# A change to a kernel

A Trainium2 kernel in Tile for eight cores. Each change is traced through the code before it is run; then its result is given, and at the end why.

## The inputs

From the reference program:

~~~python
D_MODEL = 2048
BATCH = 1
SEQ = 256
DEPTH = 1
DEC_BATCH = 1
DEC_SEQ = 256
PAST_LEN = 128
D_MIX = D_MODEL
W_RG = D_MIX // 2
RG_BLOCKS = 4
RG_BS = W_RG // RG_BLOCKS
RG_C = 8.0
CONV_W = 4
CONV_LEFT = 2
GLA_HEADS = 4
GLA_DV = (D_MIX - W_RG) // GLA_HEADS
GLA_DK = GLA_DV // 2
GK_RANK = 16
GATE_NORM = 16.0
CHUNK = 64
D_FF = 4 * D_MODEL
EPS = 1e-6
QK_W = GLA_HEADS * GLA_DK
V_W = GLA_HEADS * GLA_DV
P_IN = 2 * W_RG + 2 * QK_W + 2 * V_W + 2 * GK_RANK
kernel_name = 'hymba_style_rglru_gla_encoder'
_drawn_inputs = setup_float32
def setup_float32(seed: int = 0) -> dict:
    key = jax.random.key(0)
    ks = jax.random.split(key, 32)
    f32 = jnp.float32
    def nrm(k, shape, scale):
        return scale * jax.random.normal(k, shape, f32)
    def gain(k, n):
        return 1.0 + 0.05 * jax.random.normal(k, (DEPTH, n), f32)
    def lam(k):
        u = jax.random.uniform(k, (DEPTH, W_RG), f32, 0.9, 0.999)
        sg = u ** (1.0 / RG_C)
        return jnp.log(sg) - jnp.log1p(-sg)
    return {
        'x_prompt': jax.random.normal(ks[0], (BATCH, SEQ, D_MODEL), f32),
        'x_sample': jax.random.normal(ks[1], (DEC_BATCH, DEC_SEQ, D_MODEL), f32),
        'norm_mix_pre': gain(ks[2], D_MODEL),
        'w_in': nrm(ks[3], (DEPTH, D_MODEL, P_IN), D_MODEL ** -0.5),
        'rg_conv_w': nrm(ks[4], (DEPTH, CONV_W, W_RG), CONV_W ** -0.5),
        'rg_conv_b': nrm(ks[5], (DEPTH, W_RG), 0.02),
        'rg_a_w_fwd': nrm(ks[6], (DEPTH, RG_BLOCKS, RG_BS, RG_BS), RG_BS ** -0.5),
        'rg_a_b_fwd': nrm(ks[7], (DEPTH, W_RG), 0.02),
        'rg_i_w_fwd': nrm(ks[8], (DEPTH, RG_BLOCKS, RG_BS, RG_BS), RG_BS ** -0.5),
        'rg_i_b_fwd': nrm(ks[9], (DEPTH, W_RG), 0.02),
        'rg_lambda_fwd': lam(ks[10]),
        'rg_a_w_bwd': nrm(ks[11], (DEPTH, RG_BLOCKS, RG_BS, RG_BS), RG_BS ** -0.5),
        'rg_a_b_bwd': nrm(ks[12], (DEPTH, W_RG), 0.02),
        'rg_i_w_bwd': nrm(ks[13], (DEPTH, RG_BLOCKS, RG_BS, RG_BS), RG_BS ** -0.5),
        'rg_i_b_bwd': nrm(ks[14], (DEPTH, W_RG), 0.02),
        'rg_lambda_bwd': lam(ks[15]),
        'gla_gk_w_fwd': nrm(ks[16], (DEPTH, GK_RANK, QK_W), GK_RANK ** -0.5),
        'gla_gk_b_fwd': nrm(ks[17], (DEPTH, QK_W), 0.1),
        'gla_gk_w_bwd': nrm(ks[18], (DEPTH, GK_RANK, QK_W), GK_RANK ** -0.5),
        'gla_gk_b_bwd': nrm(ks[19], (DEPTH, QK_W), 0.1),
        'gla_norm': gain(ks[20], GLA_DV),
        'w_out': nrm(ks[21], (DEPTH, D_MIX, D_MODEL), D_MIX ** -0.5),
        'norm_mix_post': gain(ks[22], D_MODEL),
        'norm_ffn_pre': gain(ks[23], D_MODEL),
        'w_up': nrm(ks[24], (DEPTH, D_MODEL, D_FF), D_MODEL ** -0.5),
        'w_down': nrm(ks[25], (DEPTH, D_FF, D_MODEL), D_FF ** -0.5),
        'norm_ffn_post': gain(ks[26], D_MODEL),
    }
def setup_float32(seed=0):
    import zlib
    import numpy as np
    out = dict(_drawn_inputs(seed))
    spreads = {}
    factors = {'rg_a_b_fwd': 40.523,
     'rg_i_b_fwd': 23.885,
     'rg_a_b_bwd': 42.371,
     'rg_i_b_bwd': 21.993,
     'gla_gk_b_fwd': 3.536,
     'gla_gk_b_bwd': 3.623}
    for name, (base, spread) in spreads.items():
        noise = np.random.default_rng([zlib.crc32(name.encode()), seed]).standard_normal(out[name].shape)
        drawn = base * np.exp(spread * noise) if base else spread * noise
        out[name] = __import__('jax').numpy.asarray(drawn.astype(out[name].dtype))
    for name, factor in factors.items():
        out[name] = (out[name] * factor).astype(out[name].dtype)
    return out
def setup_inputs():
    return {k: jnp.asarray(v).astype(jnp.bfloat16) for k, v in setup_float32(0).items()}
~~~

## The kernel

This version passes the check below.

~~~python
from contextlib import ExitStack
import ml_dtypes
import numpy as np
import concourse.bass as bass
from concourse import mybir
F32 = mybir.dt.float32
BF = mybir.dt.bfloat16
ACT = mybir.ActivationFunctionType
OP = mybir.AluOpType
G8 = [list(range(8))]
D = 2048
EPS = 1e-6
NB = ("core_a", "core_b")
ALL = ("core_a", "core_b", "hbm")
def input_shard_spec():
    s = {
        "rg_conv_w": (None, None, NB),
        "rg_conv_b": (None, NB),
        "gla_gk_w_fwd": (None, None, NB),
        "gla_gk_w_bwd": (None, None, NB),
        "gla_gk_b_fwd": (None, NB),
        "gla_gk_b_bwd": (None, NB),
        "w_up": (None, None, ALL),
        "w_down": (None, ALL, None),
    }
    for d in ("fwd", "bwd"):
        s["rg_a_w_" + d] = (None, NB, None, None)
        s["rg_i_w_" + d] = (None, NB, None, None)
        s["rg_a_b_" + d] = (None, NB)
        s["rg_i_b_" + d] = (None, NB)
        s["rg_lambda_" + d] = (None, NB)
    return s
def _consts():
    ident = np.eye(128, dtype=np.float32)
    z = np.zeros((128, 136), np.float32)
    za = np.zeros((128, 132), np.float32)
    for p in range(128):
        r, t = p // 16, p % 16
        z[p, t * 8 + 7] = 1
        za[p, (r % 2) * 64 + t * 4 + 3] = 1
    mx = np.ones((128, 128), np.float32)
    my = np.zeros((128, 64), np.float32)
    for j in range(128):
        for i in range(128):
            if j // 64 == i // 64:
                mx[j, i] = 1.0 if i >= j else 0.0
        for i in range(64):
            my[j, i] = 1.0 if i <= j % 64 else 0.0
    i = np.arange(128)
    bs4 = (i[:, None] // 4 == i[None, :] // 4).astype(np.float32)
    bs8 = (i[:, None] // 8 == i[None, :] // 8).astype(np.float32)
    return np.concatenate([ident, mx, my, z, za, bs4, bs8], 1).astype(ml_dtypes.bfloat16)
def kernel(tc, ins, outs):
    nc = tc.nc
    V, S, P, T, Q = nc.vector, nc.scalar, nc.gpsimd, nc.tensor, nc.sync
    pid = nc.partition_id()
    n256 = (pid // 2) * 256
    n128 = (pid // 2) * 128
    s_id = pid & 1
    xs = [ins["x_prompt"], ins["x_sample"]]
    cm_d = nc.inline_tensor(_consts(), name="c_cm")
    ET = mybir.EngineType
    with tc.sbuf_pool(name="sb", bufs=1) as pool, tc.sbuf_pool(name="wk", bufs=2) as wk, \
            tc.psum_pool(name="pm", bufs=5) as pm, tc.psum_pool(name="pt", bufs=2) as pt, \
            tc.psum_pool(name="ps", bufs=1) as ps, \
            tc.manual_schedule(engines={ET.PE, ET.Activation, ET.DVE, ET.Pool, ET.SP}):
        def sb(shape, dt, name, tag=None):
            return pool.tile(shape, dt, name=name, tag=tag or name)
        def mm_tile():
            return pm.tile([128, 512], F32, name="mm")
        prm_r = [sb([12, 128], BF, "prm_r%d" % i) for i in range(2)]
        r0 = 0
        prm_ops = []
        def prow_load(ap, n):
            nonlocal r0
            prm_ops.append((r0, n, ap))
            r0 += n
            return r0 - n
        def rows(nm):
            return ins[nm][0].rearrange("(m c) -> m c", c=128)
        i_cw = prow_load(ins["rg_conv_w"][0].rearrange("j (m c) -> (j m) c", c=128), 8)
        i_cb = prow_load(rows("rg_conv_b"), 2)
        i_gkb, i_ab, i_lam = [], [], []
        for d in ("fwd", "bwd"):
            i_gkb.append(prow_load(rows("gla_gk_b_" + d), 1))
        for d in ("fwd", "bwd"):
            i_ab.append(prow_load(rows("rg_a_b_" + d), 2))
            prow_load(rows("rg_i_b_" + d), 2)
        for d in ("fwd", "bwd"):
            i_lam.append(prow_load(rows("rg_lambda_" + d), 2))
        assert r0 == 24
        idt = sb([128, 128], BF, "idt")
        P.dma_start(out=idt[:], in_=cm_d[:, 0:128])
        cmb = sb([128, 844], BF, "cmb")
        ident, maskX, maskY = idt[:], cmb[:, 128:256], cmb[:, 256:320]
        Z, ZA = cmb[:, 320:456], cmb[:, 456:588]
        w_in = ins["w_in"][0].rearrange("(k p) c -> p k c", p=128)
        def win(off, n, name, eng=Q, split=1):
            t = sb([128, 16, n], BF, name)
            for i in range(split):
                ks = slice(i * 16 // split, (i + 1) * 16 // split)
                eng.dma_start(out=t[:, ks], in_=w_in[:, ks, off])
            return t
        w_lr = win(slice(5120, 5152), 32, "w_lr", S)
        gkw = sb([32, 2, 128], BF, "gkw")
        V.memset(gkw[:], 0.0)
        prow = sb([16, 128], BF, "prow")
        P.dma_start(out=prow[:], in_=ins["norm_mix_pre"][0].rearrange("(r c) -> r c", c=128))
        P.dma_start(out=gkw[0:16, 0, :], in_=ins["gla_gk_w_fwd"][0])
        P.dma_start(out=gkw[16:32, 1, :], in_=ins["gla_gk_w_bwd"][0])
        for i, (a, n, ap) in enumerate(prm_ops):
            (S if i < 3 else P).dma_start(out=prm_r[a // 12][a % 12:a % 12 + n, :], in_=ap)
        rgw = [sb([128, 2, 256], BF, "rgw%d" % i) for i in range(4)]
        def load_rgw(i):
            nm = "rg_%s_w_%s" % (("a", "i")[i % 2], ("fwd", "bwd")[i // 2])
            Q.dma_start(out=rgw[i][:], in_=ins[nm][0, 0].rearrange("(k p) c -> p k c", p=128))
        x_sb = sb([128, 2, D], BF, "x_sb")
        def load_x(s):
            for a in range(2):
                Q.dma_start(out=x_sb[:, a, :], in_=xs[s][0, a * 128:(a + 1) * 128, :], cond=(s_id == s))
        load_x(0)
        load_x(1)
        w_rx = win(bass.ds(n256, 256), 256, "w_rx", S, 2)
        prow2 = sb([18, 128], BF, "prow2")
        Q.dma_start(out=prow2[0:16, :], in_=rows("norm_ffn_pre"))
        Q.dma_start(out=prow2[16:18, :], in_=rows("gla_norm"))
        w_qk = sb([128, 2, 16, 128], BF, "w_q")
        Q.dma_start(out=w_qk[:, 0], in_=w_in[:, :, bass.ds(n128 + 2048, 128)])
        for i in range(4):
            load_rgw(i)
        wpost = sb([128, 512], BF, "wpost")
        wfin = sb([128, 256], BF, "wfin")
        wpost8 = sb([128, 256], BF, "wpost8")
        xres = sb([128, 512], BF, "xres")
        xres8 = sb([128, 2, 256], BF, "xres8")
        def load_post(t, name, j):
            w = ins[name][0:1, :].rearrange("o (j f) -> o j f", j=j).to_broadcast([128 // j, j, D // j])
            Q.dma_start(out=t[:], in_=w)
        def load_xres(s):
            Q.dma_start(out=xres[s * 64:s * 64 + 64, :],
                        in_=xs[s][0, bass.ds(pid * 32, 16), :].rearrange("t (j f) -> (t j) f", j=4))
            Q.dma_start(out=xres8[:, s, :],
                        in_=xs[s][0, bass.ds(pid * 32 + 16, 16), :].rearrange("t (j f) -> (t j) f", j=8))
        w_gt = win(bass.ds(n256 + 1024, 256), 256, "w_gt", Q, 2)
        Q.dma_start(out=w_qk[:, 1], in_=w_in[:, :, bass.ds(n128 + 2560, 128)])
        w_q, w_k = w_qk[:, 0], w_qk[:, 1]
        w_g = win(bass.ds(n256 + 4096, 256), 256, "w_g")
        w_v = win(bass.ds(n256 + 3072, 256), 256, "w_v")
        load_post(wpost, "norm_mix_post", 4)
        Q.dma_start(out=cmb[:, 128:844], in_=cm_d[:, 128:844])
        w_o = sb([128, 4, D], BF, "w_o")
        wod = ins["w_out"][0]
        load_xres(0)
        for h in range(2):
            Q.dma_start(out=w_o[:, 2 * h:2 * h + 2, :],
                        in_=wod[bass.ds(n256 + 1024 * h, 256), :].rearrange("(k p) c -> p k c", p=128))
            if h == 0:
                load_xres(1)
                load_post(wpost8, "norm_mix_post", 8)
        w_u = sb([128, 16, 1024], BF, "w_u")
        wud = ins["w_up"][0].rearrange("(k p) c -> p k c", p=128)
        def load_wu(eng, c, k0=0, k1=16):
            eng.dma_start(out=w_u[:, k0:k1, c * 256:(c + 1) * 256], in_=wud[:, k0:k1, c * 256:(c + 1) * 256])
        load_wu(Q, 0)
        load_wu(Q, 1, 0, 8)
        epsb = sb([128, 1], F32, "epsb")
        V.memset(epsb[:], EPS)
        oneb = sb([128, 1], F32, "oneb")
        V.memset(oneb[:], 16.0 + 2.0 ** -19)
        dum = sb([128, 1], F32, "dum")
        S.activation(dum[:], epsb[:], ACT.Abs_reciprocal_sqrt)
        onesf = sb([128, 128], F32, "onesf")
        V.memset(onesf[:], 1.0)
        onesb = sb([128, 128], BF, "onesb")
        V.memset(onesb[:], 1.0)
        ones1 = sb([128, 256], F32, "ones1")
        V.memset(ones1[:], 1.0)
        PC = sb([128, 2, 257], F32, "PC")
        V.memset(PC[:, :, 0:1], 0.0)
        xp = sb([128, 2, 259], BF, "xp")
        V.memset(xp[:, :, 0:2], 0.0)
        V.memset(xp[:, :, 258:259], 0.0)
        warm = wk.tile([128, D], BF, name="part")
        V.memset(warm[:, 0:512], 0.0)
        pw = pt.tile([128, 512], F32, name="tp")
        def warm_up(n):
            for _ in range(n):
                T.matmul(pw[:], warm[:, 0:128], warm[:, 0:512], start=True, stop=True)
        warm_up(4)
        identf = sb([128, 128], F32, "identf")
        V.tensor_copy(identf[:], ident)
        wpT = sb([128, 16], F32, "wpT")
        t0 = ps.tile([128, 16], BF, name="small")
        T.transpose(t0[:], prow[:], ident[0:16, 0:16])
        V.tensor_copy(wpT[:], t0[:])
        warm_up(4)
        xT = sb([128, 16, 256], BF, "xT")
        ss = sb([128, 4], F32, "ss")
        sqj = sb([128, 1024], BF, "sqj", tag="og")
        pl = pt.tile([128, 2, 32], F32, name="tp")
        def squares(a, i):
            S.activation(sqj[:], x_sb[:, a, i * 1024:(i + 1) * 1024], ACT.Square,
                         accum_out=ss[:, 2 * i + a:2 * i + a + 1])
        for a in range(2):
            ts = slice(a * 128, (a + 1) * 128)
            for k0, n, E in (((0, 4, V), (4, 4, V), (8, 4, V), (12, 4, S)),
                             ((0, 4, V), (4, 4, V), (8, 4, S), (12, 2, V), (14, 2, S)))[a]:
                tps = pm.tile([128, 4, 128], BF, name="mm")
                for k in range(n):
                    T.transpose(tps[:, k, :], x_sb[:, a, (k0 + k) * 128:(k0 + k + 1) * 128], ident)
                if E is S:
                    for k in range(n):
                        S.activation(xT[:, k0 + k, ts], tps[:, k, :], ACT.Copy, scale=wpT[:, k0 + k:k0 + k + 1])
                else:
                    V.tensor_tensor(xT[:, k0:k0 + n, ts], tps[:, 0:n, :],
                                    wpT[:, k0:k0 + n].unsqueeze(2).to_broadcast([128, n, 128]), OP.mult)
        def lr_mm(a):
            ts = slice(a * 128, (a + 1) * 128)
            for k in range(16):
                T.matmul(pl[:, a, :], xT[:, k, ts], w_lr[:, k, :], start=(k == 0), stop=(k == 15))
        def proj(w, m0, m, ps_out):
            for k in range(16):
                T.matmul(ps_out, w[:, k, m0:m0 + m], xT[:, k, :], start=(k == 0), stop=(k == 15))
        def half(m):
            return slice(m * 256, (m + 1) * 256)
        px = [mm_tile() for _ in range(2)]
        def rx(a, kb, m, ks=None):
            for k in ks or range(kb * 8, kb * 8 + 8):
                T.matmul(px[m][:, a * 128:(a + 1) * 128], w_rx[:, k, m * 128:(m + 1) * 128], xT[:, k, a * 128:(a + 1) * 128],
                         start=(k == 0), stop=(k == 15))
        lr_mm(0)
        for m in range(2):
            rx(0, 0, m)
        lr_mm(1)
        for a in range(2):
            squares(a, 0)
        junk = wk.tile([128, D], BF, name="part")
        for a in range(2):
            xh = x_sb[:, a, 1024:2048]
            V.tensor_tensor_reduce(junk[:, a * 1024:(a + 1) * 1024], xh, xh, 1.0, 0.0, OP.mult, OP.add, ss[:, 2 + a:3 + a])
        V.tensor_tensor(ss[:, 0:2], ss[:, 0:2], ss[:, 2:4], OP.add)
        rt = sb([128, 2], F32, "rt")
        S.activation(rt[:], ss[:, 0:2], ACT.Abs_reciprocal_sqrt, bias=epsb[:], scale=1.0 / D)
        lrs = sb([128, 2, 32], BF, "lrs")
        for a in range(2):
            S.activation(lrs[:, a, :], pl[:, a, :], ACT.Copy, scale=rt[:, a:a + 1])
        S.activation(dum[:], epsb[:], ACT.Exp)
        prm = sb([128, 24], F32, "prm")
        def prm_load(i):
            t1 = ps.tile([128, 12], BF, name="small")
            T.transpose(t1[:], prm_r[i][:], ident[0:12, 0:12])
            V.tensor_copy(prm[:, i * 12:i * 12 + 12], t1[:])
        prm_load(0)
        rbp = ps.tile([128, 256], F32, name="small")
        lrT = sb([32, 256], BF, "lrT")
        tlr = pt.tile([32, 256], BF, name="tp")
        rth = sb([128, 2, 2], BF, "rth")
        V.tensor_copy(rth[:, 0], rt[:])
        V.tensor_tensor(rth[:, 1], rt[:], rth[:, 0], OP.subtract)
        cdg = sb([128, 8, 128], BF, "cdg")
        for i in range(8):
            P.tensor_scalar(cdg[:, i, :], ident, prm[:, i_cw + i:i_cw + i + 1], None, OP.mult)
        for m in range(2):
            rx(0, 1, m)
        for kb in range(2):
            rx(1, kb, 0)
        rx(1, 0, 1, range(4))
        for a in range(2):
            for i in range(2):
                T.matmul(rbp[:, a * 128:(a + 1) * 128], rth[:, i, a:a + 1].to_broadcast([128, 128]), ident,
                         start=(i == 0), stop=(i == 1))
        rb = sb([128, 256], F32, "rb")
        for a in range(2):
            T.transpose(tlr[:, a * 128:(a + 1) * 128], lrs[:, a, :], ident)
        V.tensor_copy(lrT[:], tlr[:])
        V.tensor_copy(rb[:], rbp[:])
        rx(1, 0, 1, range(4, 16))
        V.tensor_tensor(xp[:, 0, 2:258], px[0][:, 0:256], rb[:], OP.mult)
        prm_load(1)
        pg = mm_tile()
        for d in range(2):
            T.matmul(pg[:, half(d)], gkw[:, d, :], lrT[:], start=True, stop=True)
        yb = sb([128, 516], F32, "yb")
        ya = sb([128, 516], F32, "ya")
        for d in range(2):
            V.tensor_scalar(yb[:, half(d)], pg[:, half(d)], prm[:, i_gkb[d]:i_gkb[d] + 1], None, OP.add)
        V.tensor_copy(yb[:, 512:516], prm[:, i_lam[0]:i_lam[0] + 4])
        S.activation(ya[:], yb[:], ACT.Abs)
        V.tensor_tensor(xp[:, 1, 2:258], px[1][:, 0:256], rb[:], OP.mult)
        hb_ = sb([128, 8], F32, "hb_")
        V.tensor_scalar(hb_[:], prm[:, i_ab[0]:i_ab[0] + 8], 0.5, None, OP.mult)
        S.activation(ya[:], ya[:], ACT.Exp, scale=-1.0)
        S.activation(ya[:], ya[:], ACT.Ln, bias=1.0)
        S.activation(dum[:], epsb[:], ACT.Exp)
        pq = mm_tile()
        proj(w_q, 0, 128, pq[:, 0:256])
        pc = mm_tile()
        xc = sb([128, 2, 256], BF, "xc")
        for m in range(2):
            for j in range(4):
                T.matmul(pc[:, half(m)], cdg[:, j * 2 + m, :], xp[:, m, j:j + 256], start=(j == 0), stop=(j == 3))
        qk = sb([128, 2, 256], F32, "qk")
        V.scalar_tensor_tensor(qk[:, 0, :], pq[:, 0:256], 128 ** -0.5, rb[:], OP.mult, OP.mult)
        for m in range(2):
            V.tensor_scalar(xc[:, m, :], pc[:, half(m)], prm[:, i_cb + m:i_cb + m + 1], None, OP.add)
        V.scalar_tensor_tensor(yb[:], yb[:], 0.0, ya[:], OP.min, OP.subtract)
        hc = sb([128, 4], F32, "hc")
        V.tensor_scalar(hc[:], yb[:, 512:516], 4.0, None, OP.mult)
        for d in range(2):
            V.tensor_tensor_scan(PC[:, d, 1:257], ones1[:], yb[:, half(d)], 0.0, OP.mult, OP.add)
        Rr = sb([128, 2, 2, 128], F32, "Rr")
        refs = PC[:, :, 64:193:128].unsqueeze(3).to_broadcast([128, 2, 2, 128])
        P.tensor_tensor(Rr[:, 0], PC[:, 0, 1:257].rearrange("p (b t) -> p b t", b=2), refs[:, 0], OP.subtract)
        P.tensor_tensor(Rr[:, 1], refs[:, 1], PC[:, 1, 0:256].rearrange("p (b t) -> p b t", b=2), OP.subtract)
        cx = sb([128, 2, 2], F32, "cx")
        V.tensor_tensor(cx[:], PC[:, :, 128:193:64], PC[:, :, 64:129:64], OP.subtract)
        gz = sb([128, 2, 256], BF, "gz")
        gw = sb([128, 2, 256], BF, "gw")
        pgt0 = mm_tile()
        proj(w_gt, 0, 128, pgt0[:, 0:256])
        V.scalar_tensor_tensor(gz[:, 0, :], pgt0[:, 0:256], -1.0, rb[:], OP.mult, OP.mult)
        rg_all = sb([128, 12, 256], F32, "rg_all")
        a_t, rs_t, ix_t = rg_all[:, 0:4], rg_all[:, 4:8], rg_all[:, 8:12]
        ths = []
        th_all = sb([128, 4, 2, 256], F32, "th_all", tag="hall0")
        for c in range(4):
            d, m = c // 2, c % 2
            pr = mm_tile()
            th = th_all[:, c]
            for g in range(2):
                for k in range(2):
                    T.matmul(pr[:, half(g)], rgw[d * 2 + g][:, k, m * 128:(m + 1) * 128], xc[:, k, :],
                             start=(k == 0), stop=(k == 1))
            for g in range(2):
                S.activation(th[:, g, :], pr[:, half(g)], ACT.Tanh, scale=0.5,
                             bias=hb_[:, d * 4 + g * 2 + m:d * 4 + g * 2 + m + 1])
            ths.append(th)
            V.scalar_tensor_tensor(ix_t[:, c], th[:, 1, :], 1.0, xc[:, m, :], OP.add, OP.mult)
        for c in range(4):
            S.activation(a_t[:, c], ths[c][:, 0, :], ACT.Exp, scale=hc[:, c:c + 1], bias=hc[:, c:c + 1])
            P.tensor_tensor(rs_t[:, c], a_t[:, c], a_t[:, c], OP.mult)
        pgt1 = mm_tile()
        proj(w_gt, 128, 128, pgt1[:, 0:256])
        V.scalar_tensor_tensor(gz[:, 1, :], pgt1[:, 0:256], -1.0, rb[:], OP.mult, OP.mult)
        V.tensor_tensor(gw[:], gz[:], gz[:], OP.mult)
        V.tensor_scalar(gw[:], gw[:], 0.044715, 1.0, OP.mult, OP.add)
        V.tensor_tensor(gw[:], gw[:], gz[:], OP.mult)
        EF_t = sb([128, 2, 2, 256], F32, "EF", tag="hall0")
        EF = [EF_t[:, i] for i in range(2)]
        FF = [sb([128, 2, 256], BF, "FF%d" % i) for i in range(2)]
        FX = [[sb([128, 128], BF, "FX%d%d" % (i, d)) for d in range(2)] for i in range(2)]
        for i in range(2):
            S.activation(EF[i], Rr[:].rearrange("p d b t -> p d (b t)"), ACT.Exp, scale=(1.0 - 2 * i) / 16)
        S.activation(cx[:], cx[:], ACT.Exp, scale=1.0 / 16)
        def factors(i, eng):
            eng.tensor_tensor(FF[i][:], qk[:, i, :].unsqueeze(1).to_broadcast([128, 2, 256]), EF[i], OP.mult)
            for d in range(2):
                blk = 1 - d if i == 0 else d
                eng.tensor_scalar(FX[i][d][:], FF[i][:, d, blk * 128:blk * 128 + 128], cx[:, d, blk:blk + 1], None, OP.mult)
        factors(0, P)
        S.activation(gw[:], gw[:], ACT.Tanh, scale=-0.7978845608028654)
        sz = sb([128, 2, 256], BF, "sz")
        st = sb([128, 2, 256], BF, "st")
        psgs = []
        for m in range(2):
            psg = mm_tile()
            proj(w_g, m * 128, 128, psg[:, 0:256])
            psgs.append(psg)
        hall = [sb([128, 4096], BF, "hall%d" % h, tag=("w_gt", "w_g")[h]) for h in range(2)]
        rcvm_t = sb([128, 2, D], BF, "rcvm", tag="w_rx")
        mid = ExitStack()
        cc = mid.enter_context(tc.collective(replica_groups=G8, shared_outs=[rcvm_t[:], hall[0][:], hall[1][:]], sems=11))
        V.tensor_tensor(sz[:, 0, :], psgs[0][:, 0:256], rb[:], OP.mult)
        S.activation(st[:, 0, :], sz[:, 0, :], ACT.Tanh, scale=0.5)
        for c in range(4):
            V.scalar_tensor_tensor(ix_t[:, c], rs_t[:, c], 1.0, ix_t[:, c], OP.subtract, OP.mult)
        V.scalar_tensor_tensor(gw[:], gw[:], 1.0, gz[:], OP.add, OP.mult)
        V.tensor_tensor(sz[:, 1, :], psgs[1][:, 0:256], rb[:], OP.mult)
        S.activation(st[:, 1, :], sz[:, 1, :], ACT.Tanh, scale=0.5)
        S.activation(dum[:], epsb[:], ACT.Abs_reciprocal_sqrt)
        for m in range(2):
            S.activation(rs_t[:, m::2], rs_t[:, m::2], ACT.Abs_reciprocal_sqrt, scale=-16.0, bias=oneb[:])
        bsum = sb([128, 128], F32, "bsum")
        V.tensor_copy(bsum[:], cmb[:, 588:716])
        bsum8 = sb([128, 128], F32, "bsum8")
        V.tensor_copy(bsum8[:], cmb[:, 716:844])
        prm2 = sb([128, 18], F32, "prm2")
        t2_ = ps.tile([128, 18], BF, name="small")
        T.transpose(t2_[:], prow2[:], ident[0:18, 0:18])
        V.tensor_copy(prm2[:], t2_[:])
        wfT = prm2[:, 0:16]
        gnh = sb([128, 2], F32, "gnh")
        V.tensor_scalar(gnh[:], prm2[:, 16:18], 0.5, None, OP.mult)
        pk = mm_tile()
        proj(w_k, 0, 128, pk[:, 0:256])
        V.scalar_tensor_tensor(st[:], st[:], 1.0, sz[:], OP.add, OP.mult)
        V.tensor_tensor(qk[:, 1, :], pk[:, 0:256], rb[:], OP.mult)
        factors(1, V)
        A = [sb([128, 256], BF, "A%d" % j) for j in range(2)]
        mm = lambda o, l, r: T.matmul(o, l, r, start=True, stop=True)
        def scores(blk):
            qF, kF, qB, kB = [FF[i][:, d, blk * 128:(blk + 1) * 128] for d, i in ((0, 0), (0, 1), (1, 0), (1, 1))]
            pa = pt.tile([128, 192], F32, name="tp")
            mm(pa[:, 64:128], kF, qF[:, 64:128])
            mm(pa[0:64, 0:64], kF[:, 0:64], qF[:, 0:64])
            mm(pa[64:128, 0:64], kB[:, 64:128], qB[:, 0:64])
            mm(pa[0:64, 128:192], kB[:, 0:64], qB[:, 0:64])
            mm(pa[64:128, 128:192], kB[:, 64:128], qB[:, 64:128])
            t2 = wk.tile([128, 64], BF, name="t2")
            dst = A[blk][:, blk * 128:(blk + 1) * 128]
            V.tensor_tensor(dst, pa[:, 0:128], maskX, OP.mult)
            V.tensor_tensor(t2[:], pa[:, 128:192], maskY, OP.mult)
            for h in range(2):
                dq = A[blk][h * 64:h * 64 + 64, blk * 128 + h * 64:blk * 128 + h * 64 + 64]
                V.tensor_tensor(dq, dq, t2[h * 64:h * 64 + 64, :], OP.add)
        vt = sb([128, 2, 256], BF, "vt")
        def vproj(a, n=1):
            w = 256 // n
            for i in range(n):
                pv = mm_tile()
                for k in range(16):
                    T.matmul(pv[:, 0:w], xT[:, k, a * 128:(a + 1) * 128], w_v[:, k, i * w:(i + 1) * w],
                             start=(k == 0), stop=(k == 15))
                S.activation(vt[:, a, i * w:(i + 1) * w], pv[:, 0:w], ACT.Copy, scale=rt[:, a:a + 1])
        us = {}
        def rg_u(d, m):
            c = d * 2 + m
            us[d, m] = wk.tile([128, 256], F32, name="u_", bufs=4)
            P.tensor_tensor(us[d, m][:], ix_t[:, c], rs_t[:, c], OP.mult)
        def rg_scan(m):
            for d in range(2):
                u, a_ = us[d, m], a_t[:, d * 2 + m]
                if d == 0:
                    V.tensor_tensor_scan(u[:], a_, u[:], 0.0, OP.mult, OP.add)
                else:
                    V.tensor_tensor_scan(u[:, ::-1], a_[:, ::-1], u[:, ::-1], 0.0, OP.mult, OP.add)
            hm = wk.tile([128, 256], F32, name="hsum")
            (P if m == 0 else V).tensor_tensor(hm[:], us[0, m][:], us[1, m][:], OP.add)
            return hm
        mixT = sb([128, 4, 2, 8, 16], BF, "mixT")
        def tok(ap):
            return ap.rearrange("p (s h t) -> p s h t", s=8, h=2)
        def mix(m, hm, h):
            V.tensor_tensor(mixT[:, m, h], tok(hm[:])[:, :, h, :], tok(gw[:, m, :])[:, :, h, :], OP.mult)
        for m in range(2):
            for d in range(2):
                rg_u(d, m)
        vproj(0)
        hm0 = rg_scan(0)
        scores(0)
        scores(1)
        for d in range(2):
            j, i = (0, 1) if d == 0 else (1, 0)
            pa = mm_tile()
            T.matmul(pa[:, 0:128], FX[1][d][:], FX[0][d][:], start=True, stop=True)
            S.copy(A[j][:, i * 128:(i + 1) * 128], pa[:, 0:128])
        vproj(1, 2)
        mix(0, hm0, 0)
        hm1 = rg_scan(1)
        mix(1, hm1, 0)
        po = [mm_tile(), pt.tile([128, 512], F32, name="tp")]
        pcsA = [mm_tile() for _ in range(4)] + [pt.tile([128, 256], F32, name="tp")]
        def wout(pcs, h, ks, c):
            lo, hi = ((0, 512), (512, 1024), (1024, 1536), (1536, 1792), (1792, 2048))[c]
            for k in ks:
                T.matmul(pcs[c][:, 0:hi - lo], mixT[:, k, h, :, :].rearrange("p s t -> p (s t)"),
                         w_o[:, k, lo:hi], start=(k == 0), stop=(k == 3))
        osq = sb([128, 2, 2, 128], BF, "osq")
        og = sb([128, 2, 2, 128], F32, "og")
        ro = sb([128, 2, 128], F32, "ro")
        def pv_mm(h, m):
            for j in range(2):
                T.matmul(po[h][:, m * 128:(m + 1) * 128], vt[:, j, m * 128:(m + 1) * 128],
                         tok(A[j][:])[:, :, h, :], start=(j == 0), stop=(j == 1))
        def o_sq(h):
            S.activation(osq[:, h], po[h][:, 0:256].rearrange("p (m t) -> p m t", m=2), ACT.Square)
        def o_gate(h):
            for m in range(2):
                V.scalar_tensor_tensor(og[:, h, m].rearrange("p (s t) -> p s t", t=16),
                                       po[h][:, m * 128:(m + 1) * 128].rearrange("p (s t) -> p s t", t=16),
                                       gnh[:, m:m + 1], tok(st[:, m, :])[:, :, h, :], OP.mult, OP.mult)
        def o_stat(h):
            pss = ps.tile([128, 128], F32, name="small")
            for m in range(2):
                T.matmul(pss[:], onesb[:], osq[:, h, m], start=(m == 0), stop=(m == 1))
            S.activation(ro[:, h], pss[:], ACT.Abs_reciprocal_sqrt, scale=1.0 / 256, bias=epsb[:])
        def o_mix(h):
            V.tensor_tensor(mixT[:, 2:4, h].rearrange("p m s t -> p m (s t)"), og[:, h],
                            ro[:, h].unsqueeze(1).to_broadcast([128, 2, 128]), OP.mult)
        pv_mm(0, 0)
        for c in range(2):
            wout(pcsA, 0, (0,), c)
        pv_mm(0, 1)
        o_sq(0)
        for c in range(2, 5):
            wout(pcsA, 0, (0,), c)
        for m in range(2):
            pv_mm(1, m)
        o_sq(1)
        o_stat(0)
        o_gate(0)
        o_mix(0)
        for c in range(5):
            wout(pcsA, 0, (1,), c)
        o_stat(1)
        mix(0, hm0, 1)
        mix(1, hm1, 1)
        o_gate(1)
        o_mix(1)
        w_d = [sb([128, 8, 512], BF, "w_d%d" % c, tag=("hall0", "rg_all", "w_v", "xT")[c]) for c in range(4)]
        wdd = ins["w_down"][0].rearrange("(k p) c -> p k c", p=128)
        def load_wd(eng, c):
            eng.dma_start(out=w_d[c][:], in_=wdd[:, :, c * 512:(c + 1) * 512])
        x1 = sb([128, 4, 256], F32, "x1")
        e2 = sb([128, 4], F32, "e2")
        uT = sb([128, 8, 2, 256], BF, "uT", tag="x_sb")
        def evac(i, out, in_):
            if i % 2:
                S.copy(out, in_)
            else:
                V.tensor_copy(out, in_)
        def a2a(cc, rcv, part, sem):
            return cc.remote_dma_broadcast_einops(rcv, part, remote_sem=sem,
                                                  rearrange="R (S t) f -> S (R t) f", sizes={"t": 16})
        groups = ((0, 1), (1, 1), (2, 2))
        pieces = ((0, 1, 0, 2), (0, 1, 2, 2), (1, 1, 0, 4), (2, 2, 0, 4))
        def a2a8(cc, rcv, part, sem):
            return cc.remote_dma_broadcast_einops(
                rcv.rearrange("p (r f) -> p r f", r=8), part, remote_sem=sem,
                rearrange="R (S t) (j f) -> S (t j) R f", sizes={"t": 16, "j": 8})
        def hpieceB(q):
            return hall[1][:, q * 2048:(q + 1) * 2048].rearrange("p (r f) -> p r f", r=8)
        def hpiece(i):
            q0, nq, j0, nj = pieces[i]
            o, n = (q0 * 4 + j0) * 256, nq * nj * 256
            return hall[0][:, o:o + n].rearrange("p (r f) -> p r f", r=8)
        def keep_warm(n, rhs):
            pw = mm_tile()
            for _ in range(n):
                T.matmul(pw[:], ident, rhs, start=True, stop=True)
        sems = list(cc.sems)
        pmx = []
        def mid_sel(js):
            if not pmx:
                pmx.append(pt.tile([128, 512], F32, name="tp"))
            for j in js:
                T.matmul(pmx[0][:], ZA[:, 3 - j:131 - j], rcvm_t[:, 0, j * 512:(j + 1) * 512], start=(j == 0), stop=(j == 3))
        def finish_mid():
            s1 = wk.tile([128, 1], F32, name="s1")
            jk = wk.tile([128, 512], BF, name="jk")
            tm = wk.tile([128, 512], F32, name="tm")
            S.activation(jk[:], pmx[0][:], ACT.Square, accum_out=s1[:])
            V.tensor_tensor(tm[:], pmx[0][:], wpost[:], OP.mult)
            yield
            pst = ps.tile([128, 1], F32, name="small")
            T.matmul(pst[:], bsum[:], s1[:], start=True, stop=True)
            r1 = wk.tile([128, 1], F32, name="r1")
            S.activation(r1[:], pst[:], ACT.Abs_reciprocal_sqrt, scale=1.0 / D, bias=epsb[:])
            x1b = wk.tile([128, 512], BF, name="x1b")
            hT = sb([128, 4, 4, 32], BF, "hT0")
            incs = []
            def xpart(i):
                q0, nq = groups[i]
                cs = slice(q0 * 128, (q0 + nq) * 128)
                V.scalar_tensor_tensor(x1b[:, cs], tm[:, cs], r1[:], xres[:, cs], OP.mult, OP.add)
            xpart(0)
            xpart(1)
            yield
            for i, (q0, nq) in enumerate(groups):
                tp = pt.tile([128, 2, 128], BF, name="tp")
                for q in range(nq):
                    T.transpose(tp[:, q, :], x1b[:, (q0 + q) * 128:(q0 + q + 1) * 128], ident)
                for n, (pq, _, j0, nj) in enumerate(pieces):
                    if pq != q0:
                        continue
                    js = slice(j0, j0 + nj)
                    V.tensor_tensor(hT[:, q0:q0 + nq, js], tp[:, 0:nq].rearrange("p q (s j) -> p q j s", j=4)[:, :, js],
                                    wfT.rearrange("p (j q) -> p q j", j=4)[:, q0:q0 + nq, js].unsqueeze(3)
                                    .to_broadcast([128, nq, nj, 32]), OP.mult)
                    incs.append(cc.remote_dma_broadcast_einops(
                        hpiece(n), hT[:, q0:q0 + nq, js].rearrange("p q j s -> p (q j s)"),
                        remote_sem=sems[5 + n], repeat="R p f -> S p R f"))
                if i == 0:
                    xpart(2)
                yield
            x1h = sb([128, 512], F32, "x1h0", tag="qk")
            V.scalar_tensor_tensor(x1h[:], tm[:], r1[:], xres[:], OP.mult, OP.add)
            for s in range(2):
                for c in range(2):
                    Q.dma_start(out=x1[c::2, s, :], in_=x1h[s * 64:s * 64 + 64, c * 256:(c + 1) * 256])
            load_post(wfin, "norm_ffn_post", 8)
            yield
            for i in range(4):
                cc.wait_inc(sems[5 + i], incs[i], acquire=[hpiece(i)])
            yield
        def finish_midB():
            rcv = rcvm_t[:, 1]
            ta, tb = [wk.tile([128, 512], F32, name="tm") for _ in range(2)]
            V.tensor_tensor(ta[:], rcv[:, 0:512], rcv[:, 512:1024], OP.add)
            V.tensor_tensor(tb[:], rcv[:, 1024:1536], rcv[:, 1536:2048], OP.add)
            V.tensor_tensor(ta[:], ta[:], tb[:], OP.add)
            s1 = wk.tile([128, 2], F32, name="s1m")
            jk = wk.tile([128, 512], BF, name="jk")
            for s in range(2):
                S.activation(jk[:, half(s)], ta[:, half(s)], ACT.Square, accum_out=s1[:, s:s + 1])
            V.tensor_tensor(tb[:].rearrange("p (s f) -> p s f", s=2), ta[:].rearrange("p (s f) -> p s f", s=2),
                            wpost8[:].unsqueeze(1).to_broadcast([128, 2, 256]), OP.mult)
            yield
            pst = ps.tile([128, 2], F32, name="small")
            T.matmul(pst[:], bsum8[:], s1[:], start=True, stop=True)
            r1 = wk.tile([128, 2], F32, name="r1m")
            S.activation(r1[:], pst[:], ACT.Abs_reciprocal_sqrt, scale=1.0 / D, bias=epsb[:])
            x1b = wk.tile([128, 512], BF, name="x1b")
            for s in range(2):
                V.scalar_tensor_tensor(x1[:, 2 + s, :], tb[:, half(s)], r1[:, s:s + 1], xres8[:, s, :], OP.mult, OP.add)
                S.copy(x1b[:, half(s)], x1[:, 2 + s, :])
            yield
            hT = sb([128, 2, 8, 2, 16], BF, "hT1")
            incs = []
            for q in range(2):
                tp = pt.tile([128, 2, 128], BF, name="tp")
                for s in range(2):
                    T.transpose(tp[:, s, :], x1b[:, s * 256 + q * 128:s * 256 + q * 128 + 128], ident)
                V.tensor_tensor(hT[:, q], tp[:].rearrange("p s (t j) -> p j s t", j=8),
                                wfT.rearrange("p (j q) -> p q j", j=8)[:, q].unsqueeze(2).unsqueeze(3)
                                .to_broadcast([128, 8, 2, 16]), OP.mult)
                incs.append(cc.remote_dma_broadcast_einops(
                    hpieceB(q), hT[:, q].rearrange("p j s t -> p (j s t)"),
                    remote_sem=sems[9 + q], repeat="R p f -> S p R f"))
                yield
            for q in range(2):
                cc.wait_inc(sems[9 + q], incs[q], acquire=[hpieceB(q)])
            yield
        def stat_mid():
            s2 = wk.tile([128, 4], F32, name="s2")
            jk = wk.tile([128, 512], BF, name="jk")
            for b in range(4):
                S.activation(jk[:, 0:256], x1[:, b, :], ACT.Square, accum_out=s2[:, b:b + 1])
                if b == 1:
                    yield
            yield
            pst2 = ps.tile([128, 4], F32, name="small")
            T.matmul(pst2[:], bsum8[:], s2[:], start=True, stop=True)
            ms = wk.tile([128, 4], F32, name="ms")
            V.tensor_scalar(ms[:], pst2[:], 1.0 / D, EPS, OP.mult, OP.add)
            V.tensor_tensor(ms[:], ms[:], ms[:], OP.mult)
            V.tensor_scalar(e2[:], ms[:], EPS, None, OP.mult)
        fin0 = finish_mid()
        part = wk.tile([128, D], BF, name="part")
        incA = []
        cutsA = ((0, 512), (512, 1024), (1024, 1536), (1536, 2048))
        for c in range(5):
            wout(pcsA, 0, (2, 3), c)
            lo, hi = ((0, 512), (512, 1024), (1024, 1536), (1536, 1792), (1792, 2048))[c]
            evac((1, 0, 1, 0, 1)[c], part[:, lo:hi], pcsA[c][:, 0:hi - lo])
            if c != 3:
                i = len(incA)
                cs = slice(*cutsA[i])
                incA.append(a2a(cc, rcvm_t[:, 0, cs], part[:, cs], sems[i]))
        for i in range(4):
            cc.wait_inc(sems[i], incA[i], acquire=[rcvm_t[:, 0, cutsA[i][0]:cutsA[i][1]]])
        load_wu(P, 1, 8, 16)
        partB = wk.tile([128, D], BF, name="part")
        pend = []
        def flush():
            while pend:
                c, pcs = pend.pop(0)
                evac(0 if c == 0 else 1, partB[:, c * 512:(c + 1) * 512], pcs[:])
        def fillB():
            for c in range(4):
                pcs = mm_tile()
                for k in range(4):
                    T.matmul(pcs[:], mixT[:, k, 1, :, :].rearrange("p s t -> p (s t)"),
                             w_o[:, k, c * 512:(c + 1) * 512], start=(k == 0), stop=(k == 3))
                    if k == 3:
                        pend.append((c, pcs))
                    yield
        fB = fillB()
        def fill(n):
            k = 0
            for _ in fB:
                k += 1
                if k == n:
                    return
            keep_warm(n - k, w_o[:, 0, 0:512])
        fill(5)
        flush()
        mid_sel((0, 1))
        mid_sel((2, 3))
        next(fin0)
        fill(3)
        next(fin0)
        flush()
        fill(3)
        next(fin0)
        flush()
        fill(2)
        next(fin0)
        flush()
        fill(3)
        next(fin0)
        flush()
        incB = a2a8(cc, rcvm_t[:, 1], partB[:], sems[4])
        load_wu(P, 2)
        load_wu(P, 3)
        next(fin0)
        cc.wait_inc(sems[4], incB, acquire=[rcvm_t[:, 1]])
        next(fin0, None)
        def up(pu, f, i):
            q0, nq, j0, nj = pieces[i]
            hp = hpiece(i)
            for q in range(nq):
                for j in range(nj):
                    o = (q * nj + j) * 32
                    T.matmul(pu[:, 0:256], w_u[:, (j0 + j) * 4 + q0 + q, f * 128:(f + 1) * 128],
                             hp[:, :, o:o + 32].rearrange("p r (s t) -> p s r t", s=2),
                             start=(q0 + q + j0 + j == 0), stop=(q0 + q + j0 + j == 6))
        def upB(pu, f):
            for q in range(2):
                for j in range(8):
                    T.matmul(pu[:, 0:256], w_u[:, j * 2 + q, f * 128:(f + 1) * 128],
                             hpieceB(q)[:, :, j * 32:j * 32 + 32].rearrange("p r (s t) -> p s r t", s=2),
                             start=(q + j == 0), stop=(q + j == 8))
        def up_out(pu, h, f):
            rl = wk.tile([128, 256], F32, name="rl")
            S.activation(rl, pu[:, 0:256], ACT.Relu)
            V.tensor_tensor(uT[:, f, h, :], rl, rl, OP.mult)
        fin1 = finish_midB()
        stm = stat_mid()
        pus = [mm_tile() for _ in range(4)]
        fill(3)
        for i in range(3):
            for f in range(4):
                up(pus[f], f, i)
        next(fin1)
        for f in range(8):
            if f < 4:
                pu = pus[f]
                up(pu, f, 3)
            else:
                pu = mm_tile()
                for i in range(4):
                    up(pu, f, i)
            up_out(pu, 0, f)
            if f == 2:
                next(fin1)
            if f == 4:
                next(fin1)
                next(fin1)
                for c in range(4):
                    load_wd(P, c)
        next(fin1)
        for f in range(8):
            pu = mm_tile()
            upB(pu, f)
            up_out(pu, 1, f)
            if f > 4:
                next(stm, None)
        mid.close()
        rcvd_t = [sb([128, 2, D], BF, "rcvd%d" % h, tag=("w_q", "w_rx")[h]) for h in range(2)]
        yall = sb([128, 4, 8, 256], BF, "yall", tag="w_o")
        with tc.collective(replica_groups=G8, shared_outs=[rcvd_t[0][:], rcvd_t[1][:], yall[:]], sems=14) as cc:
            sems = list(cc.sems)
            waits = {}
            pfs = {}
            outq = [[] for _ in range(4)]
            outd = [outs[i][0].rearrange("(r h t) (j f) -> h (t j) r f", h=2, t=16, j=8) for i in range(2)]
            def down(h, s, hooks):
                part = wk.tile([128, D], BF, name="part")
                b = h * 2 + s
                last = b == 3
                rcv = rcvd_t[h][:, s]
                waits[b] = []
                cuts = ((0, 512), (512, 1024), (1024, 1536), (1536, 1792), (1792, 2048)) if last else \
                    ((0, 512), (512, 1024), (1024, 1536), (1536, 2048))
                sent = 0
                for c, (lo, hi) in enumerate(cuts):
                    pd = mm_tile()
                    for k in range(8):
                        T.matmul(pd[:, 0:hi - lo], uT[:, k, h, s * 128:(s + 1) * 128],
                                 w_d[lo // 512][:, k, lo % 512:lo % 512 + hi - lo], start=(k == 0), stop=(k == 7))
                        for fn in hooks.get((c, k), ()):
                            fn()
                    evac((0, 1, 1, 0, 1)[c] if last else c, part[:, lo:hi], pd[:, 0:hi - lo])
                    if last and c in (1, 3, 4):
                        sem = sems[3 + (1, 3, 4).index(c)]
                        cs = slice(sent, hi)
                        waits[b].append((sem, a2a(cc, rcv[:, cs], part[:, cs], sem), rcv[:, cs]))
                        sent = hi
                    elif not last and c == 3:
                        waits[b].append((sems[b], a2a8(cc, rcv, part[:], sems[b]), rcv))
                    for fn in hooks.get(c, ()):
                        fn()
            def reduce_(b):
                for sem, n_, ap in waits[b]:
                    cc.wait_inc(sem, n_, acquire=[ap])
                rcv = rcvd_t[b // 2][:, b % 2]
                if b == 3:
                    pf = pt.tile([128, 256], F32, name="tp")
                    for j in range(8):
                        T.matmul(pf[:], Z[:, 7 - j:135 - j], rcv[:, j * 256:(j + 1) * 256], start=(j == 0), stop=(j == 7))
                        if j == 3:
                            keep_warm(3, w_d[0][:, 0, :])
                    f_ = pf[:]
                else:
                    ta, tb = [wk.tile([128, 512], F32, name="tm") for _ in range(2)]
                    V.tensor_tensor(ta[:], rcv[:, 0:512], rcv[:, 512:1024], OP.add)
                    V.tensor_tensor(tb[:], rcv[:, 1024:1536], rcv[:, 1536:2048], OP.add)
                    V.tensor_tensor(ta[:], ta[:], tb[:], OP.add)
                    fs = wk.tile([128, 256], F32, name="rl")
                    V.tensor_tensor(fs[:], ta[:, 0:256], ta[:, 256:512], OP.add)
                    f_ = fs[:]
                pfs[b] = f_
            def squares_(b):
                f_ = pfs[b]
                s1 = wk.tile([128, 1], F32, name="s1")
                jk = wk.tile([128, 512], BF, name="jk")
                S.activation(jk[:, 0:256], f_, ACT.Square, accum_out=s1[:])
                tmf = wk.tile([128, 256], F32, name="tmf")
                V.tensor_tensor(tmf[:], f_, wfin[:], OP.mult)
                if b < 3:
                    hl = wk.tile([128, 2], BF, name="hl")
                    V.tensor_copy(hl[:, 0:1], s1[:])
                    V.tensor_tensor(hl[:, 1:2], s1[:], hl[:, 0:1], OP.subtract)
                    s1 = hl
                pfs[b] = s1, tmf
            def norm(b):
                s1, tmf = pfs[b]
                pst = ps.tile([128, 1], F32, name="small")
                if b < 3:
                    for i in range(2):
                        T.matmul(pst[:], cmb[:, 716:844], s1[:, i:i + 1], start=(i == 0), stop=(i == 1))
                else:
                    T.matmul(pst[:], bsum8[:], s1[:], start=True, stop=True)
                r1 = wk.tile([128, 1], F32, name="r1")
                S.activation(r1[:], pst[:], ACT.Abs_reciprocal_sqrt, scale=1.0 / D, bias=e2[:, b:b + 1])
                y = wk.tile([128, 256], BF, name="y")
                V.scalar_tensor_tensor(y[:], tmf[:], r1[:], x1[:, b, :], OP.mult, OP.add)
                pfs[b] = y
            def send(b, parts=(0,), n_=1):
                for i in parts:
                    rw = slice(i * 128 // n_, (i + 1) * 128 // n_)
                    dst = yall[rw, b]
                    sem = sems[6 + b + i + (b == 3)]
                    outq[b].append((sem, cc.remote_dma_broadcast_einops(
                        dst, pfs[b][rw, :], remote_sem=sem, repeat="R p f -> S p R f"), dst, rw))
            def store(b, engs=(Q, S)):
                for i, (sem, n_, dst, rw) in enumerate(outq[b]):
                    cc.wait_inc(sem, n_, acquire=[dst])
                    engs[i % 2].dma_start(out=outd[b % 2][b // 2][rw], in_=dst)
            L = lambda fn, b: (lambda: fn(b))
            down(0, 0, {})
            down(0, 1, {1: [L(reduce_, 0), L(squares_, 0)], 2: [L(norm, 0)]})
            send(0)
            down(1, 0, {1: [L(reduce_, 1), L(squares_, 1), L(store, 0)], 2: [L(norm, 1)]})
            send(1)
            down(1, 1, {0: [L(reduce_, 2)], (1, 6): [L(store, 1)], 1: [L(squares_, 2)], (3, 3): [L(norm, 2), lambda: send(2, (0,), 2)]})
            send(2, (1,), 2)
            store(2, (S, Q))
            reduce_(3)
            squares_(3)
            norm(3)
            send(3, range(4), 4)
            store(3)
~~~

## The check

Each version is built for the chip and then run in the instruction-level simulator with its race detector on. The run must end, and the outputs must be finite and agree with the reference within bounds. A version can fail by a data race, a semaphore race, a deadlock, NaN or inf, wrong values, a read of memory that it has not written, or a refusal by the build. The simulator fills memory that was never written with NaN and refuses most reads of bytes that still belong to an earlier tile. Tile gives a tile its slot at its first write; tiles of one tag take their slots in the order in which the code first writes them, while other ready work may be reordered; a deadlock over slots is found when the kernel is built.

## Change 1, to the kernel above

~~~diff
--- before.py
+++ after.py
@@ -257,9 +257,6 @@
         rth = sb([128, 2, 2], BF, "rth")
         V.tensor_copy(rth[:, 0], rt[:])
         V.tensor_tensor(rth[:, 1], rt[:], rth[:, 0], OP.subtract)
-        cdg = sb([128, 8, 128], BF, "cdg")
-        for i in range(8):
-            P.tensor_scalar(cdg[:, i, :], ident, prm[:, i_cw + i:i_cw + i + 1], None, OP.mult)
         for m in range(2):
             rx(0, 1, m)
         for kb in range(2):
@@ -276,6 +273,14 @@
         V.tensor_copy(rb[:], rbp[:])
         rx(1, 0, 1, range(4, 16))
         V.tensor_tensor(xp[:, 0, 2:258], px[0][:, 0:256], rb[:], OP.mult)
+        xc = sb([128, 2, 256], BF, "xc")
+        ca = sb([128, 2, 256], F32, "ca")
+        def conv(E, m):
+            cw = lambda j: prm[:, i_cw + j * 2 + m:i_cw + j * 2 + m + 1]
+            E.tensor_scalar(ca[:, m, :], xp[:, m, 0:256], cw(0), prm[:, i_cb + m:i_cb + m + 1], OP.mult, OP.add)
+            for j in range(1, 4):
+                E.scalar_tensor_tensor(xc[:, m, :] if j == 3 else ca[:, m, :], xp[:, m, j:j + 256], cw(j), ca[:, m, :],
+                                       OP.mult, OP.add)
         prm_load(1)
         pg = mm_tile()
         for d in range(2):
@@ -287,6 +292,7 @@
         V.tensor_copy(yb[:, 512:516], prm[:, i_lam[0]:i_lam[0] + 4])
         S.activation(ya[:], yb[:], ACT.Abs)
         V.tensor_tensor(xp[:, 1, 2:258], px[1][:, 0:256], rb[:], OP.mult)
+        conv(P, 1)
         hb_ = sb([128, 8], F32, "hb_")
         V.tensor_scalar(hb_[:], prm[:, i_ab[0]:i_ab[0] + 8], 0.5, None, OP.mult)
         S.activation(ya[:], ya[:], ACT.Exp, scale=-1.0)
@@ -294,15 +300,9 @@
         S.activation(dum[:], epsb[:], ACT.Exp)
         pq = mm_tile()
         proj(w_q, 0, 128, pq[:, 0:256])
-        pc = mm_tile()
-        xc = sb([128, 2, 256], BF, "xc")
-        for m in range(2):
-            for j in range(4):
-                T.matmul(pc[:, half(m)], cdg[:, j * 2 + m, :], xp[:, m, j:j + 256], start=(j == 0), stop=(j == 3))
+        conv(V, 0)
         qk = sb([128, 2, 256], F32, "qk")
         V.scalar_tensor_tensor(qk[:, 0, :], pq[:, 0:256], 128 ** -0.5, rb[:], OP.mult, OP.mult)
-        for m in range(2):
-            V.tensor_scalar(xc[:, m, :], pc[:, half(m)], prm[:, i_cb + m:i_cb + m + 1], None, OP.add)
         V.scalar_tensor_tensor(yb[:], yb[:], 0.0, ya[:], OP.min, OP.subtract)
         hc = sb([128, 4], F32, "hc")
         V.tensor_scalar(hc[:], yb[:, 512:516], 4.0, None, OP.mult)
~~~

### Trace

1. The diff, hunk by hunk.
 - Hunk 1 removes `cdg` ([128, 8, 128] BF, own tag) and eight `P.tensor_scalar` writes reading `ident` and `prm` columns 0..7.
 - Hunk 2 moves `xc` earlier, adds `ca` ([128, 2, 256] F32, own tag) and defines `conv(E, m)`: one `tensor_scalar` and three `scalar_tensor_tensor` over `xp`, `prm`, `ca` and `xc`.
 - Hunk 3 calls `conv(P, 1)` after the write of `xp[:, 1, 2:258]`.
 - Hunk 4 removes `pc = mm_tile()`, its eight matmuls and its two V evacuations, and calls `conv(V, 0)` before the `qk[:, 0, :]` write. No explicit semaphore or collective is touched.

2. Hunk 1: does anything still read `cdg`? Its only reader was `T.matmul(pc[:, half(m)], cdg[:, j * 2 + m, :], ...)`, which is removed in hunk 4. Among the waits that go are that of the `cdg` writes on P after `prm_load(0)`, PE after P's eight writes and V's `xp` writes, and V after the eight matmuls. Space per partition: `cdg` was 8·128·2 = 2048 bytes and `ca` is 2·256·4 = 2048 bytes. `xc` keeps its size and tag. The SBUF total is unchanged.

3. Are the coefficients the same? `prow_load` starts at 0 with the convolution weights: 8 rows as `(j m) c`, so row j·2+m holds tap j of channel block m. Then `i_cb` = 8 with 2 rows, and the gk biases take 10 and 11. `cw(j)` reads column `i_cw + j * 2 + m`, the index that `cdg[:, j * 2 + m, :]` used.
 - For m = 1 the columns are 1, 3, 5, 7 with bias column 9.
 - For m = 0 they are 0, 2, 4, 6 with bias column 8.
 The late binding of `cw` is harmless because it is redefined in each call with that call's `m`.

4. Is `prm` written by then? `prm_load(0)` copies 12 transposed rows into `prm[:, 0:12]`, before both calls. Columns 0..9 lie in it, so the later `prm_load(1)`, which writes 12..23, does not matter. The `prm_r[0]` rows come from the DMAs with a < 12: 8 + 2 + 1 + 1 = 12 rows, all present.

5. Hunk 2 by hand, m = 1 on P.
 - First: `ca[:, 1, :]` = `xp[:, 1, 0:256]`·cw(0) + bias.
 - j = 1: `ca` = `xp[:, 1, 1:257]`·cw(1) + `ca`.
 - j = 2: the same with `xp[:, 1, 2:258]`.
 - j = 3: the destination becomes `xc[:, 1, :]`, from `xp[:, 1, 3:259]`·cw(3) + `ca`.
 The reach is columns 0..258. Columns 0:2 and 258:259 are zeroed by the V memsets, and 2:258 by `V.tensor_tensor(xp[:, 1, 2:258], px[1]..., rb[:], OP.mult)`, immediately before the call. For m = 0 the matching write precedes the definition of `conv`. No unwritten byte is read.

6. Are the values equal to the old path? The old one formed sum over j of diag(w_j)·xp in fp32 PSUM, then added the bias with a BF output. `cdg` held bf16 copies of weights that were bf16 inputs, so it was exact. The new one starts with the bias and adds the four products in F32, rounding once to BF at j = 3. Only the fp32 addition order differs; PE accumulates in fp32 and both vector-type engines compute elementwise in fp32. The difference is far below one bf16 rounding except for occasional ties.

7. Is the in-place update of `ca` safe? For j = 1 and 2, output and second input are the identical access pattern, element for element. The Trainium skill warns about partial overlap between input and output in the two-port modes; here there is no shift, and a two-tensor operation has no two-port mode. `xp` and `ca` are separate tiles, so the odd bf16 offset of `xp` shifts nothing in the destination.

8. Does a same-engine chain need a wait? Each trip reads `ca` written by the preceding instruction on its engine. The Trainium skill says DVE's drain does not make a same-engine read-after-write safe, and that GpSimd cores are not mutually ordered by program order. These are tile accesses, so Tile records the RAW edges and emits the waits. `manual_schedule` fixes engine order; the kernel has same-engine chains such as `ya` through three activations with no hand-written wait. On GpSimd each core also reads only its own 16 partitions here.

9. Are the operands legal? For P: `xp`, `ca`, `xc` and `prm` are all SBUF, so the ban on GpSimd touching PSUM is not met. `px[1]` is read by V, not by P. The pointer scalars are `prm` columns, [128, 1] F32; `tensor_scalar` takes two of the same dtype, as required. Starts: bf16 offsets 0, 2, 4, 6 bytes plus a plane of 518 bytes, all multiples of 2; F32 offsets are multiples of 4. All operands start at partition 0, so the different-quadrant hazard does not arise on V.

10. Can GpSimd run `scalar_tensor_tensor` with a bf16 and an F32 tensor? V runs such a mix in `V.scalar_tensor_tensor(ix_t[:, c], th[:, 1, :], 1.0, xc[:, m, :], ...)`. On P the unchanged lines show `tensor_tensor` and `tensor_scalar`, with BF outputs from F32 inputs in `factors(0, P)`, but no `scalar_tensor_tensor`. The Trainium skill does not say whether this opcode is accepted on that engine. Nothing printed refuses it; it stays the open residue.

11. Ordering across engines. `xc` is written by P (half 1) and V (half 0) in disjoint columns. Readers are `T.matmul(pr[:, half(g)], rgw[...], xc[:, k, :])` and `ix_t` on V; both follow the two calls in program order, so RAW edges to P and V exist. `ca[:, 0]` and `ca[:, 1]` are disjoint too.

12. Hunk 4: does losing one `mm` tile disturb the five slots? The sequence is now px0, px1, pg, pq, pgt0, pr0, pr1, pr2, pr3, pgt1, psg0, psg1, pk. Five back stand the last `tps` for pgt0, px0 for pr0, px1 for pr1, pg for pr2 and pq for pr3. Their last readers are the `xT` evacuation, the two `xp` writes, the `yb` biases and the `qk[:, 0, :]` write, all earlier in the code. From pgt1 on the five-back neighbours are what they were. At the later peak, `po[0]` plus four of `pcsA` still takes five, following the same tiles.

13. Could the engine queues form a cycle? P's `conv(P, 1)` waits on V's `xp[:, 1]` write, which waits on `rb` and `px[1]`. V's `conv(V, 0)` waits only on V and earlier tiles. V does not wait on P between these. PE's `proj(w_q...)` needs only `w_q` and `xT`, and the first two `pr` matmuls then wait for V and for P. P's next work, `Rr`, follows V's `PC` scans, which need `yb` and nothing from PE after `pg`. Every edge points backward in the code, so no cycle.

14. Weighing. No race, slot, range or value fault was found. The riskiest new access is P's read of `xp[:, 1, j:j + 256]`, closed by the `xp[:, 1, 2:258]` write directly before it plus the edge memsets. The single uncertainty is acceptance of `scalar_tensor_tensor` on GpSimd at build time (step 10). The forecast is a pass, with a refusal by the build as the only live alternative.

Verdict before the run: it passes the check (chance of passing: 82 in 100).

### Result

The version was refused by the build.

~~~text
ValueError: I-429: Engine Pool is invalid for TensorScalarPtr instruction. Must be DVE. A scalar_tensor_tensor runs only on the Vector engine (DVE), and the compiler refuses the program. Use nc.vector.scalar_tensor_tensor
~~~

## Trying a fix

Step 10 left this open. Pool in the message is P in `conv(P, 1)`; its three `E.scalar_tensor_tensor` calls are the refused form, TensorScalarPtr, which only DVE takes. The repair can multiply and then add separately on P, keeping half 1 there. No other printed call on P uses it.

~~~diff
--- before.py
+++ after.py
@@ -279,7 +279,12 @@
             cw = lambda j: prm[:, i_cw + j * 2 + m:i_cw + j * 2 + m + 1]
             E.tensor_scalar(ca[:, m, :], xp[:, m, 0:256], cw(0), prm[:, i_cb + m:i_cb + m + 1], OP.mult, OP.add)
+            tap = wk.tile([128, 256], F32, name="rl") if E is P else None
             for j in range(1, 4):
-                E.scalar_tensor_tensor(xc[:, m, :] if j == 3 else ca[:, m, :], xp[:, m, j:j + 256], cw(j), ca[:, m, :],
-                                       OP.mult, OP.add)
+                dst = xc[:, m, :] if j == 3 else ca[:, m, :]
+                if E is P:
+                    E.tensor_scalar(tap[:], xp[:, m, j:j + 256], cw(j), None, OP.mult)
+                    E.tensor_tensor(dst, tap[:], ca[:, m, :], OP.add)
+                else:
+                    E.scalar_tensor_tensor(dst, xp[:, m, j:j + 256], cw(j), ca[:, m, :], OP.mult, OP.add)
         prm_load(1)
         pg = mm_tile()
~~~

P now runs only `tensor_scalar` and `tensor_tensor`, both already used on it, and V keeps the fused form. The product tile shares tag `rl`, same shape and dtype, so it adds no space and is free long before `up_out`. Each tap is the same F32 product and sum. The remaining risk is the first `tensor_scalar` on P with two pointer scalars, `prm` columns 1 and 9, a form no unchanged P line shows; that risk is small. Chance of passing: 87 in 100.

The patched version passed the check.

The run confirms that the build accepts the split taps and the two-pointer `tensor_scalar` on `P`; it was not run on a chip. The patch cures the fault and keeps block 1 on `P`, giving up the fused form there: seven Pool instructions where `conv(P, 1)` wrote four. Calling `conv(V, 1)` would also avoid the refused form, but give up the Pool half. "P now runs only" holds inside `conv`; elsewhere `P` also issues DMAs.

## Why change 1 failed

The rule that decides the case comes from the build's message: a `scalar_tensor_tensor` runs on the Vector engine alone, whatever its two operations are. Before the change, each such instruction was written on `V`; the convolution ran as matmuls on PE, and for it `P` only scaled `ident` with a one-scalar `tensor_scalar`.

On a chip. The build refuses this version, so no program exists and nothing reaches a chip.

The trace in hindsight. Step 10 asked the right question and noted that the unchanged lines show the form on `V` but not on `P`. It added "Nothing printed refuses it" and left the question open, but the absence of a printed refusal is no evidence that the build accepts the form. The kernel hinted at the answer: the helper `factors(i, eng)`, which takes either engine, uses only `tensor_scalar` and `tensor_tensor`. Step 14 named the refusal as the sole alternative but weighted it too low.

Step 12 holds: with `pc` gone, pgt1 still has pgt0 five back. Step 9 checked memories and dtypes for `P` but not the opcode, which was the deciding item; its claim that `tensor_scalar` may take two pointer scalars is borne out by the patched version, which keeps that instruction on `P`. Step 13 is loose where it says that the `PC` scans need nothing from PE after `pg`: `V` runs in its written order, so the scans stand behind the `qk[:, 0, :]` write, which waits for `pq`. That edge also points backward, so its conclusion of no cycle stands. No second fault showed.

To carry over. When a helper takes the engine as a parameter, check each instruction in it against each engine passed; `scalar_tensor_tensor` is refused on GpSimd, while `tensor_scalar` and `tensor_tensor` were accepted there in this kernel.
